# Two gated attention layers with output projections, the first using selected keys

A Trainium2 kernel in Tile, and a series of changes to it. Each change is traced through the code, then its result is given.

The kernel is unrolled over 484 units, each a quarter of one projection tile. `products` issues a unit's twelve hi/lo matmuls, and later stages of each tile and head run as hooks of later units, after that unit's products. PE and SP issue in program order throughout. Activation, DVE and Pool do so only until unit 46, after which ready work may be reordered. Layer 0 first picks 128 keys per query with `dve.max` and `match_replace` rounds that wait in `fill`, and `to_mask` opens its attention. Each head's scores, softmax, transposition and value product end in `gate` and `rest`, which write the `bh` and `bl` tiles read by the output projection, and PSUM is split into three `s`, one `sm`, three `pj` and one `o` bank.

## The inputs

The reference program's inputs, by name, type and shape:

~~~text
x: float32 [1, 512, 2048]
a_norm: float32 [1, 2048]
a_w_in: float32 [1, 2048, 6224]
a_q_norm: float32 [1, 128]
a_k_norm: float32 [1, 128]
a_w_out: float32 [1, 2048, 2048]
b_norm: float32 [1, 2048]
b_w_in: float32 [1, 2048, 5120]
b_q_norm: float32 [1, 128]
b_k_norm: float32 [1, 128]
b_w_out: float32 [1, 2048, 2048]
c_norm: float32 [0, 2048]
c_w_in: float32 [0, 2048, 12288]
c_gn: float32 [0, 4096]
c_w_out: float32 [0, 4096, 2048]
d_norm: float32 [0, 2048]
d_w_in: float32 [0, 2048, 8208]
d_f_bias: float32 [0, 16]
d_q_norm: float32 [0, 128]
d_k_norm: float32 [0, 128]
d_w_out: float32 [0, 2048, 2048]
~~~

## The kernel

This version passes the check below.

~~~python
from contextlib import ExitStack
from types import SimpleNamespace
import numpy as np
import concourse.bass as bass
import concourse.tile as tile
from concourse import mybir
from concourse.masks import make_identity
F32 = mybir.dt.float32
F32R = mybir.dt.float32r
BF = mybir.dt.bfloat16
AF = mybir.ActivationFunctionType
OP = mybir.AluOpType
PSUM = bass.MemoryType.PSUM
DRAM = bass.MemoryType.DRAM
P = 128
T = 512
D = 2048
KT = D // P
NQ = T // P
HEADS = 16
GROUP = 4
IDXH = 16
KEEP = 128
EPS = 1e-6
NEG = -1e30
GONE = -3e38
BASE = {1: 0, 0: 2, 2: 3, 3: 6}
QOFF = {qt: b * P for qt, b in BASE.items()}
BANK = {3: (0, 0), 2: (1, 0), 0: (1, 384), 1: (2, 0)}
BLK = 32
class Tile:
    def __init__(self, name, src, X, done, cols=P, t0=0, single=False):
        self.name, self.src, self.X, self.done, self.cols, self.t0 = name, src, X, done, cols, t0
        self.single = single
        self.raw = [None] * 4
        self.cut = [None] * 4
        self.z = None
class Paced:
    def __init__(self, engine, per_column):
        self.engine, self.per_column, self.until = engine, per_column, 0.0
    def __getattr__(self, name):
        f = getattr(self.engine, name)
        def issue(out, *args, **kw):
            n = int(np.prod(out.shape[1:])) if name != "max" else int(np.prod(args[0].shape[1:]))
            self.until += 0.07 + self.per_column * n
            return f(out, *args, **kw)
        return issue
    def slot(self, t):
        self.until = max(self.until, t)
class Layer:
    def __init__(self, L, w, wo, X, qg, kg):
        self.L, self.w, self.wo, self.X, self.qg, self.kg = L, w, wo, X, qg, kg
        self.q, self.sc, self.g, self.B, self.V, self.K = {}, {}, {}, {}, {}, {}
        self.qslot = {}
        self.head = 0
        self.slot = -10
        self.open = True
def build(tc, a):
    nc = tc.nc
    ctx = ExitStack()
    pool = lambda name, bufs=1, **k: ctx.enter_context(tc.tile_pool(name=name, bufs=bufs, **k))
    cp = pool("const")
    ap = pool("acts")
    bp = pool("branch")
    wp = pool("weights")
    kp = pool("work")
    dp = pool("dram", space=DRAM)
    pp = pool("psum", space=PSUM)
    E = mybir.EngineType
    ctx.enter_context(tc.manual_schedule(engines={E.PE, E.SP}))
    opening = ExitStack()
    opening.enter_context(tc.manual_schedule(engines={E.Activation, E.DVE, E.Pool}))
    def t512(tag, name, dt=F32, bufs=None, p=None, cols=T):
        return (p or kp).tile([P, cols], dt, tag=tag, name=name, **({"bufs": bufs} if bufs else {}))
    def tmp(name):
        return t512("t", name, bufs=5)
    def small(tag, name, bufs=2):
        return kp.tile([P, NQ], F32, tag=tag, name=name, bufs=bufs)
    def ps(tag, name, bufs):
        return pp.tile([P, T], F32, tag=tag, name=name, bufs=bufs)
    pss = lambda name: ps("s", name, 3)
    psm = lambda name: ps("sm", name, 1)
    units = []
    hooks = {}
    fill = []
    now = [0]
    SPLIT = 2
    def later(k, f, first=False):
        fs = hooks.setdefault(now[0] + k, [])
        fs.insert(0 if first else len(fs), f)
    def at(slot, f):
        hooks.setdefault(slot, []).append(f)
    OPENING = 46
    SLOT, SPARE = 2.6, 0.5
    dve, gps = Paced(nc.vector, 1.05e-3), Paced(nc.gpsimd, 2.1e-3)
    loads = []
    def plan_loads():
        seen = {}
        for i, (t, q) in enumerate(units):
            key = (t.name, q if t.single else q // 2)
            if key not in seen:
                seen[key] = len(loads)
                loads.append([t, q, 1 if t.single else 2, i])
            loads[seen[key]][3] = i
    RAW = 3
    issued = [0]
    def load(upto, most=99):
        while most and issued[0] < len(loads) and (issued[0] < RAW or loads[issued[0] - RAW][3] <= upto):
            t, q, m, _ = loads[issued[0]]
            raw = wp.tile([P, 4 * m, t.cols], F32, tag="raw", name=f"raw_{t.name}_{q}", bufs=RAW)
            src = t.src.rearrange("p (k n) -> p k n", n=t.cols)
            nc.sync.dma_start(raw, src[:, 4 * q:4 * (q + m)])
            for k in range(m):
                t.raw[q + k] = raw[:, 4 * k:4 * k + 4]
            issued[0] += 1
            most -= 1
    def split(i):
        if i >= len(units):
            return
        t, q = units[i]
        hi = wp.tile([P, 4, t.cols], F32R, tag="whi", name=f"whi_{t.name}_{q}", bufs=3)
        lo = wp.tile([P, 4, t.cols], F32R, tag="wlo", name=f"wlo_{t.name}_{q}", bufs=3)
        r = t.raw[q]
        nc.scalar.copy(hi, r)
        eng = gps if fill else dve
        eng.tensor_tensor(lo, r, hi.bitcast(F32), op=OP.subtract)
        t.cut[q] = (hi, lo)
    def products(i):
        t, q = units[i]
        if q == 0:
            t.z = ps("pj", f"z_{t.name}", 3)
        hi, lo = t.cut[q]
        o = t.z[:t.cols, :T - t.t0]
        for k in range(4):
            kt = 4 * q + k
            xh, xl = (x[:, t.t0:] for x in t.X[kt])
            nc.tensor.matmul(o, lhsT=hi[:, k], rhs=xh, start=kt == 0, stop=False)
            nc.tensor.matmul(o, lhsT=hi[:, k], rhs=xl, start=False, stop=False)
            nc.tensor.matmul(o, lhsT=lo[:, k], rhs=xh, start=False, stop=kt == KT - 1)
        if q == 3:
            t.done(t.z)
    def add(t, quarters=range(4)):
        units.extend((t, q) for q in quarters)
    gains = cp.tile([P, 2 * KT + 4], F32, name="gains")
    ident = cp.tile([P, P], F32, name="ident")
    make_identity(nc, ident)
    ones = cp.tile([P, 1], F32, name="ones")
    dve.memset(ones, 1.0)
    ones_bf = cp.tile([P, 1], BF, name="ones_bf")
    dve.memset(ones_bf, 1.0)
    mhalf = cp.tile([P, NQ], F32, name="mhalf")
    dve.memset(mhalf, -0.5)
    cos = cp.tile([P, T], F32, name="cos")
    sin = cp.tile([P, T], F32, name="sin")
    mask = cp.tile([P, 1280], BF, name="mask")
    def colsum(sq, name):
        t = psm(name)
        for j in range(NQ):
            nc.tensor.matmul(t[:, j:j + 1], lhsT=sq[:, j * P:(j + 1) * P], rhs=ones, start=True, stop=True)
        return t[:, :NQ]
    def bcast(col, name):
        t = psm(name)
        for j in range(NQ):
            nc.tensor.transpose(t[:, j * P:(j + 1) * P], col[:, j:j + 1].to_broadcast([P, P]), ident)
        return t
    def cut_hi(hi, src):
        nc.scalar.copy(hi, src)
    def cut_lo(lo, src, hi):
        dve.tensor_tensor(lo, src, hi.bitcast(F32), op=OP.subtract)
    def layer_stats(Y, ssum):
        L = Y.L
        s = colsum(ssum, f"ss{L}")
        def columns():
            ms = small("ms", f"ms{L}", 1)
            dve.tensor_scalar(ms, s, 1.0 / D, EPS, op0=OP.mult, op1=OP.add)
            Y.rc = small("rc", f"rc{L}", 1)
            gps.tensor_tensor(Y.rc, ms, mhalf, op=OP.pow)
            Y.ce = small("ce", f"ce{L}", 1)
            dve.tensor_scalar(Y.ce, ms, EPS, None, op0=OP.mult)
            Y.cq = small("cq", f"cq{L}", 1)
            dve.tensor_scalar(Y.cq, ms, EPS * P, None, op0=OP.mult)
        def rows():
            b = bcast(Y.rc, f"rb{L}")
            def keep():
                Y.rstd = cp.tile([P, T], F32, tag="rstd", name=f"rstd{L}")
                nc.scalar.copy(Y.rstd, b)
            later(1, keep)
        later(1, columns)
        later(2, rows)
    def rope(z, g, name):
        t1 = tmp(f"t1_{name}")
        t2 = tmp(f"t2_{name}")
        dve.scalar_tensor_tensor(t1, z, g, cos, op0=OP.mult, op1=OP.mult)
        for o, i in ((0, 64), (64, 0)):
            dve.scalar_tensor_tensor(t2[o:o + 64], z[i:i + 64], g[i:i + 64], sin[i:i + 64],
                                           op0=OP.mult, op1=OP.mult)
        dve.tensor_tensor(t1, t1, t2, op=OP.add)
        return t1
    def square(z, name):
        sq = t512("sq", f"sq_{name}", bufs=1)
        nc.scalar.activation(sq, z, AF.Square)
        return sq
    class Norm:
        def __init__(self, z, name):
            self.name = name
            self.sq = square(z, name)
            self.b = [t512(f"b{i}", f"b{i}_{name}", BF, bufs=1) for i in range(3)]
            nc.scalar.copy(self.b[0], self.sq)
        def middle(self):
            dve.tensor_tensor(self.sq, self.sq, self.b[0], op=OP.subtract)
            nc.scalar.copy(self.b[1], self.sq)
            dve.tensor_tensor(self.b[2], self.sq, self.b[1], op=OP.subtract)
        def sums(self):
            t = psm(f"cs_{self.name}")
            for j in range(NQ):
                for i in range(3):
                    nc.tensor.matmul(t[:, j:j + 1], lhsT=self.b[i][:, j * P:(j + 1) * P], rhs=ones_bf,
                                     start=i == 0, stop=i == 2)
            return t[:, :NQ]
    def k_tile(Y, g):
        n = f"k{Y.L}_{g}"
        early = Y.L == 0 and g == 1
        v = SimpleNamespace()
        def s1():
            v.n = Norm(v.z, n)
            v.r = rope(v.z, Y.kg, n)
        def s2():
            v.n.middle()
        def s2b():
            v.s = v.n.sums()
        def s3():
            u = small("u", f"u_{n}")
            dve.scalar_tensor_tensor(u, v.s, 1.0 / P, Y.ce, op0=OP.mult, op1=OP.add)
            v.rk = small("rk", f"rk_{n}", 1)
            gps.tensor_tensor(v.rk, u, mhalf, op=OP.pow)
        def s4():
            v.b = bcast(v.rk, f"b_{n}")
        def s5():
            dve.tensor_tensor(v.r, v.r, v.b, op=OP.mult)
            p, th, tl = (bp, "bh15", "bl15") if early else (kp, "kh", "kl")
            kh = t512(th, f"kh_{n}", F32R, p=p)
            kl = t512(tl, f"kl_{n}", F32R, p=p)
            cut_hi(kh, v.r)
            Y.K[g] = (kh, kl)
        def s6():
            cut_lo(Y.K[g][1], v.r, Y.K[g][0])
        def done(z):
            v.z = z
            for k, f in ((1, s1), (2, s2), (3, s2b), (4, s3), (5, s4), (6, s5), (7, s6)):
                later(k, f)
        add(Tile(n, Y.w[16 + g], Y.X, done))
    def v_tile(Y, g):
        n = f"v{Y.L}_{g}"
        early = Y.L == 0 and g == 1
        v = SimpleNamespace()
        def s1():
            v.t = tmp(f"vt_{n}")
            dve.tensor_tensor(v.t, v.z, Y.rstd, op=OP.mult)
        def s2():
            v.p = psm(f"tv_{n}")
            for j in range(NQ):
                nc.tensor.transpose(v.p[:, j * P:(j + 1) * P], v.t[:, j * P:(j + 1) * P], ident)
        def s3():
            p, th, tl = (bp, "bh14", "bl14") if early else (kp, "vh", "vl")
            vh = t512(th, f"vh_{n}", F32R, p=p)
            vl = t512(tl, f"vl_{n}", F32R, p=p)
            cut_hi(vh, v.p)
            cut_lo(vl, v.p, vh)
            Y.V[g] = (vh, vl)
        def done(z):
            v.z = z
            for k, f in ((1, s1), (2, s2), (3, s3)):
                later(k, f)
        add(Tile(n, Y.w[20 + g], Y.X, done))
    def q_tile(Y, h):
        n = f"q{Y.L}_{h}"
        early = Y.L == 0 and h < 8
        v = SimpleNamespace()
        def s1():
            v.n = Norm(v.z, n)
            v.r = rope(v.z, Y.qg, n)
        def s2b():
            v.s = v.n.sums()
        def s2():
            v.n.middle()
            p, th, tl = (bp, f"bh{9 - h % 4}", f"bl{9 - h % 4}") if early else (kp, "qh", "ql")
            qh = t512(th, f"qh_{n}", F32R, p=p)
            ql = t512(tl, f"ql_{n}", F32R, p=p)
            cut_hi(qh, v.r)
            cut_lo(ql, v.r, qh)
            Y.q[h] = (qh, ql)
        def s3():
            u = small("u", f"u_{n}")
            dve.tensor_tensor(u, v.s, Y.cq, op=OP.add)
            sc = small("sc", f"sc_{n}", 6)
            gps.tensor_tensor(sc, u, mhalf, op=OP.pow)
            Y.sc[h] = sc
        def done(z):
            v.z = z
            Y.qslot[h] = now[0]
            for k, f in ((1, s1), (2, s2), (3 + early, s2b), (4 + early, s3)):
                later(k, f)
        add(Tile(n, Y.w[h], Y.X, done))
    def g_tile(Y, h):
        n = f"g{Y.L}_{h}"
        early = Y.L == 0 and h < 8
        v = SimpleNamespace()
        def s1():
            v.gz = tmp(f"gz_{n}")
            dve.tensor_tensor(v.gz, v.z, Y.rstd, op=OP.mult)
            v.th = tmp(f"th_{n}")
            nc.scalar.activation(v.th, v.gz, AF.Tanh, scale=0.5)
        def s2():
            if early:
                u = t512(f"b{'hl'[h % 2]}{11 - h % 4 // 2}", f"gu_{n}", p=bp)
            else:
                u = t512("gu", f"gu_{n}", bufs=2)
            dve.scalar_tensor_tensor(u, v.th, 1.0, v.gz, op0=OP.add, op1=OP.mult)
            Y.g[h] = u
        def done(z):
            v.z = z
            later(1, s1)
            later(2, s2)
        add(Tile(n, Y.w[24 + h], Y.X, done))
    QT = (3, 2, 0, 1)
    def attend(Y, h):
        n = f"{Y.L}_{h}"
        qh, ql = Y.q.pop(h)
        kh, kl = Y.K[h // GROUP]
        v = SimpleNamespace()
        banks = [pss(f"s{i}_{n}") for i in range(3)]
        part = {qt: banks[b][:, c:c + (qt + 1) * P] for qt, (b, c) in BANK.items()}
        for qt in QT:
            w = (qt + 1) * P
            tok = slice(qt * P, qt * P + P)
            nc.tensor.matmul(part[qt], lhsT=qh[:, tok], rhs=kh[:, :w], start=True, stop=False)
            nc.tensor.matmul(part[qt], lhsT=qh[:, tok], rhs=kl[:, :w], start=False, stop=False)
            nc.tensor.matmul(part[qt], lhsT=ql[:, tok], rhs=kh[:, :w], start=False, stop=True)
        def soft():
            v.S = t512("S", f"S{n}", cols=1280)
            v.sm = small("sm", f"sm{n}", 1)
            sc = Y.sc.pop(h)
            mx = small("mx", f"mx{n}", 1)
            nb = small("nb", f"nb{n}", 1)
            for qt in QT:
                off, w, c = QOFF[qt], (qt + 1) * P, slice(qt, qt + 1)
                s = v.S[:, off:off + w]
                dve.tensor_tensor_reduce(s, part[qt], mask[:, off:off + w], op0=OP.add, op1=OP.max,
                                               scale=1.0, scalar=GONE, accum_out=mx[:, c])
                dve.scalar_tensor_tensor(nb[:, c], mx[:, c], -1.0, sc[:, c], op0=OP.mult, op1=OP.mult)
                nc.scalar.activation(s, s, AF.Exp, bias=nb[:, c], scale=sc[:, c], accum_out=v.sm[:, c])
        def norm():
            ri = small("ri", f"ri{n}", 1)
            dve.reciprocal(ri, v.sm)
            for qt in QT:
                r = v.S[:, QOFF[qt]:QOFF[qt] + (qt + 1) * P]
                nc.scalar.activation(r, r, AF.Copy, scale=ri[:, qt:qt + 1])
        def turn():
            u = t512("ph", f"u{n}", cols=1280)
            for j in range(4):
                src = v.S.rearrange("p (t j a) -> p j t a", j=4, a=BLK)[:, j]
                dve.transpose(u.rearrange("p (j t b) -> p j t b", j=4, b=BLK)[:, j], src)
            v.u = u
            v.t = t512("S", f"pt{n}", cols=1280)
        def move(js):
            for j in js:
                for i in range(4):
                    nc.sync.dma_start(v.t[BLK * j:BLK * j + BLK, 320 * i:320 * i + 320],
                                      v.u[BLK * i:BLK * i + BLK, 320 * j:320 * j + 320])
        def cuts(hi, lo):
            if 0 in hi:
                v.ph = t512("ph", f"ph{n}", F32R, cols=1280)
                v.pl = t512("pl", f"pl{n}", F32R, cols=1280)
            for i in hi:
                o = slice(640 * i, 640 * i + 640)
                cut_hi(v.ph[:, o], v.t[:, o])
            for i in lo:
                o = slice(640 * i, 640 * i + 640)
                cut_lo(v.pl[:, o], v.t[:, o], v.ph[:, o])
        def pv():
            vh, vl = Y.V[h // GROUP]
            v.o = ps("o", f"o{n}", 1)
            o = v.o.rearrange("p (q i b) -> p q i b", q=NQ, b=BLK)
            hi, lo = (x.rearrange("p (i t b) -> p t i b", i=4, b=BLK) for x in (v.ph, v.pl))
            runs = ((0, slice(0, 3, 2), slice(BASE[0], BASE[2] + 1, 1)),
                    (0, slice(1, 4, 2), slice(BASE[1], BASE[3] + 1, 6)),
                    (1, slice(1, 4), slice(BASE[1] + 1, BASE[3] + 2, 3)),
                    (2, slice(2, 4), slice(BASE[2] + 2, BASE[3] + 3, 3)),
                    (3, slice(3, 4), slice(BASE[3] + 3, BASE[3] + 4)))
            for c, (l, r) in enumerate(((vh, hi), (vl, hi), (vh, lo))):
                for m, (kt, q, t) in enumerate(runs):
                    nc.tensor.matmul(o[:, q], lhsT=l[:, kt * P:kt * P + P], rhs=r[:, t],
                                     start=m == 0 and c == 0, stop=m == 4 and c == 2)
        def gate():
            v.og = tmp(f"og{n}")
            dve.scalar_tensor_tensor(v.og, v.o, 0.5, Y.g.pop(h), op0=OP.mult, op1=OP.mult)
            bh = t512(f"bh{h}", f"bh{n}", F32R, p=bp)
            cut_hi(bh, v.og)
            bl = t512(f"bl{h}", f"bl{n}", F32R, p=bp)
            Y.B[h] = (bh, bl)
        def rest():
            cut_lo(Y.B[h][1], v.og, Y.B[h][0])
        later(1, soft, True)
        for k, f in ((2, norm), (2, turn), (3, lambda: move((0, 1))), (4, lambda: move((2, 3))),
                     (7, lambda: cuts((0, 1), (0, 1))), (9, pv), (10, gate), (11, rest)):
            later(k, f)
    def maybe_attend(Y):
        h = Y.head
        apart = 7 if h >= HEADS - 2 or (Y.L == 0 and h < 12) else 8
        if h < HEADS and Y.open and h in Y.qslot and now[0] >= Y.qslot[h] + 4 and now[0] >= Y.slot + apart:
            Y.head, Y.slot = h + 1, now[0]
            attend(Y, h)
    def mixer_tiles(Y):
        for g in range(HEADS // GROUP):
            k_tile(Y, g)
            v_tile(Y, g)
            for h in range(GROUP * g, GROUP * g + GROUP):
                q_tile(Y, h)
                if h % GROUP:
                    g_tile(Y, h - 1)
            g_tile(Y, h)
    def out_tiles(Y, evac):
        ts = []
        for n in range(KT):
            ts.append(Tile(f"o{Y.L}_{n}", Y.wo[n], Y.B, lambda z, n=n: evac(n, z), single=n < 3))
        for t in ts[:3]:
            add(t, range(3))
        for t in ts[:3]:
            add(t, (3,))
        for t in ts[3:]:
            add(t)
    X0, X1 = {}, {}
    A = Layer(0, a["w_a"], a["w_ao"], X0, gains[:, 32:33], gains[:, 33:34])
    B = Layer(1, a["w_b"], a["w_bo"], X1, gains[:, 34:35], gains[:, 35:36])
    A.open = False
    xs = [t512(f"b{'hl'[kt % 2]}{kt // 2}", f"x{kt}", p=bp) for kt in range(KT)]
    def take(X, kt, x, g, L):
        xh = t512(f"xh{kt}", f"xh{L}_{kt}", F32R, p=ap)
        xl = t512(f"xl{kt}", f"xl{L}_{kt}", F32R, p=ap)
        nc.scalar.activation(xh, x, AF.Copy, scale=g)
        dve.scalar_tensor_tensor(xl, x, g, xh.bitcast(F32), op0=OP.mult, op1=OP.subtract)
        X[kt] = (xh, xl)
    ssum = t512("S", "ssum0", cols=1280)[:, :T]
    def x_square(kt):
        if kt == 0:
            nc.scalar.activation(ssum, xs[kt], AF.Square)
        else:
            sq = square(xs[kt], f"x{kt}")
            gps.tensor_tensor(ssum, ssum, sq, op=OP.add)
    cosi = t512("bh15", "cosi", p=bp)
    sini = t512("bl15", "sini", p=bp)
    KH = t512("bh14", "KH", F32R, p=bp)
    KL = t512("bl14", "KL", F32R, p=bp)
    wi = t512("bh13", "wi", p=bp)
    wc = t512("bl8", "wc", p=bp)[:, :NQ * IDXH].rearrange("p (j h) -> p j h", h=IDXH)
    acc = {qt: t512(tag, f"acc{qt}", p=bp) for qt, tag in ((1, "bl13"), (2, "bh12"), (3, "bl12"))}
    NI = T - P
    def key_tile():
        v = SimpleNamespace()
        def s1():
            v.k2 = tmp("ki2")
            for o, i in ((0, 32), (32, 0)):
                nc.scalar.copy(v.k2[o:o + 32], v.z[i:i + 32])
            nc.scalar.copy(wi[:16], v.z[64:80])
            v.kr = tmp("kir")
            dve.tensor_tensor(v.kr[:64], v.z[:64], cosi[:64], op=OP.mult)
            dve.tensor_tensor(v.k2[:64], v.k2[:64], sini[:64], op=OP.mult)
            dve.tensor_tensor(v.kr[:64], v.kr[:64], v.k2[:64], op=OP.add)
        def s2():
            for o in (0, 64):
                nc.scalar.copy(KH[o:o + 64], v.kr[:64])
            v.t = psm("wt")
            for j in range(1, NQ):
                nc.tensor.transpose(v.t[:, 16 * j:16 * j + 16], wi[:16, j * P:(j + 1) * P], ident[:16, :16])
        def s3():
            for o in (0, 64):
                dve.tensor_tensor(KL[o:o + 64], v.kr[:64], KH[:64].bitcast(F32), op=OP.subtract)
            dve.tensor_copy(wc[:, 1:], v.t[:, 16:64].rearrange("p (j h) -> p j h", h=16))
        def done(z):
            v.z = z
            for k, f in ((1, s1), (2, s2), (3, s3)):
                later(k, f)
        return Tile("idx", a["w_idx"], X0, done, cols=80, single=True)
    def index_tile(j):
        v = SimpleNamespace()
        def s1():
            v.sw = tmp(f"sw{j}")
            for o, i in ((0, 32), (32, 0), (64, 96), (96, 64)):
                nc.scalar.copy(v.sw[o:o + 32, :NI], v.z[i:i + 32, :NI])
            v.r = tmp(f"qir{j}")
            dve.tensor_tensor(v.r[:, :NI], v.z[:, :NI], cosi[:, P:], op=OP.mult)
        def s2():
            dve.tensor_tensor(v.sw[:, :NI], v.sw[:, :NI], sini[:, P:], op=OP.mult)
            gps.tensor_tensor(v.r[:, :NI], v.r[:, :NI], v.sw[:, :NI], op=OP.add)
        def s3():
            v.Q = []
            for b in range(2):
                s = slice(64 * b, 64 * b + 64)
                Q = t512(f"b{'hl'[b]}{11 - j % 2}", f"Q{2 * j + b}", F32R, p=bp)
                nc.scalar.copy(Q[s, :NI], v.r[s, :NI])
                v.Q.append(Q)
        def s4():
            for b in range(2):
                s = slice(64 * b, 64 * b + 64)
                o = slice(64 - 64 * b, 128 - 64 * b)
                dve.tensor_tensor(v.Q[b][o, :NI], v.r[s, :NI], v.Q[b][s, :NI].bitcast(F32),
                                        op=OP.subtract)
        def score(b):
            v.b = {}
            for qt in (3, 2, 1):
                w = (qt + 1) * P
                S = v.b[qt] = pss(f"is{2 * j + b}_{qt}")
                lt = v.Q[b][:, (qt - 1) * P:qt * P]
                nc.tensor.matmul(S[:, :w], lhsT=lt, rhs=KH[:, :w], start=True, stop=False)
                nc.tensor.matmul(S[:, :w], lhsT=lt, rhs=KL[:, :w], start=False, stop=True)
        def gather(b):
            h = 2 * j + b
            for qt in (3, 2, 1):
                w = (qt + 1) * P
                rel = tmp(f"rel{h}_{qt}")
                c = wc[:, qt, h:h + 1]
                nc.scalar.activation(rel[:, :w], v.b[qt][:, :w], AF.Relu)
                if h == 0:
                    dve.tensor_scalar(acc[qt][:, :w], rel[:, :w], c, None, op0=OP.mult)
                else:
                    dve.scalar_tensor_tensor(acc[qt][:, :w], rel[:, :w], c, acc[qt][:, :w],
                                                   op0=OP.mult, op1=OP.add)
        def done(z):
            v.z = z
            for k, f in ((1, s1), (2, s2), (3, s3), (4, s4), (6, lambda: score(0)),
                         (7, lambda: (gather(0), score(1))), (8, lambda: gather(1))):
                later(k, f)
            if j == IDXH // 2 - 1:
                later(8, scale)
        return Tile(f"qi{j}", a["w_a"][40 + j], X0, done, t0=P, single=j == 0)
    m8 = {}
    def scale():
        for qt in (1, 2, 3):
            m8[qt] = t512(f"b{'hlh'[qt - 1]}{5 - qt // 3}", f"m8_{qt}", p=bp)[:, :8]
        c = small("u", "rc2")
        dve.tensor_scalar(c, A.rc, 1.0 / 32, None, op0=OP.mult)
        for qt in (3, 2, 1):
            w = (qt + 1) * P
            s = acc[qt][:, :w]
            dve.scalar_tensor_tensor(c[:, qt:qt + 1], A.rc[:, qt:qt + 1], 1.0, c[:, qt:qt + 1],
                                           op0=OP.mult, op1=OP.mult)
            dve.scalar_tensor_tensor(s, s, c[:, qt:qt + 1], A.rstd[:, :w], op0=OP.mult, op1=OP.mult)
            d = acc[qt][:, qt * P:w]
            gps.affine_select(d, d, pattern=[[-1, P]], base=0, channel_multiplier=1,
                                    compare_op=OP.is_ge, fill=NEG)
        for r in range(KEEP // 8):
            for qt in (3, 2, 1):
                fill.append(lambda qt=qt: best(qt))
            for qt in (3, 2, 1):
                fill.append(lambda qt=qt: strike(qt))
        for qt in (3, 2, 1):
            fill.append(lambda qt=qt: to_mask(qt))
    def best(qt):
        dve.max(m8[qt], acc[qt][:, :(qt + 1) * P])
    def strike(qt):
        s = acc[qt][:, :(qt + 1) * P]
        dve.match_replace(s, m8[qt], s, GONE)
    def to_mask(qt):
        w = (qt + 1) * P
        dve.tensor_scalar(mask[:, QOFF[qt]:QOFF[qt] + w], acc[qt][:, :w], GONE / 2, NEG,
                                op0=OP.is_gt, op1=OP.mult)
        if qt == 1:
            A.open = True
    def causal(qt):
        w = (qt + 1) * P
        m = mask[:, QOFF[qt]:QOFF[qt] + w]
        nc.gpsimd.memset(m, 0.0)
        gps.affine_select(m, m, pattern=[[-1, w]], base=qt * P, channel_multiplier=1,
                                compare_op=OP.is_ge, fill=NEG)
    h1 = dp.tile([KT, P, T], F32, name="h1")
    ssum1 = []
    def residual(src, n, L):
        res = tmp(f"res{L}_{n}")
        nc.sync.dma_start(res, src[n])
        return res
    res = {}
    def evac0(n, z):
        def s1():
            r = res.pop((0, n))
            dve.tensor_tensor(r, z, r, op=OP.add)
            nc.sync.dma_start(h1[n], r)
            take(X1, n, r, gains[:, KT + n:KT + n + 1], 1)
            if n == 0:
                ssum1.append(t512("S", "ssum1", cols=1280)[:, :T])
                nc.scalar.activation(ssum1[0], r, AF.Square)
            else:
                sq = square(r, f"h{n}")
                gps.tensor_tensor(ssum1[0], ssum1[0], sq, op=OP.add)
        later(1, s1)
        if n == KT - 1:
            later(4, lambda: layer_stats(B, ssum1[0]))
    def evac1(n, z):
        def s1():
            r = res.pop((1, n))
            w = T // 2 if n == KT - 1 else T
            for c in range(0, T, w):
                dve.tensor_tensor(r[:, c:c + w], z[:, c:c + w], r[:, c:c + w], op=OP.add)
                nc.sync.dma_start(a["out"][n][:, c:c + w], r[:, c:c + w])
        later(1, s1)
    first = (key_tile(), index_tile(0))
    for q in range(4):
        for t in first:
            add(t, (q,))
    for j in range(1, IDXH // 2):
        add(index_tile(j))
    mixer_tiles(A)
    first_out = len(units)
    out_tiles(A, evac0)
    second = len(units)
    mixer_tiles(B)
    second_out = len(units)
    out_tiles(B, evac1)
    for L, start, src in ((0, first_out, a["xT"]), (1, second_out, h1)):
        for i in range(start, start + 4 * KT):
            t, q = units[i]
            if q == 2:
                n = int(t.name.split("_")[1])
                at(i, lambda n=n, L=L, src=src: res.__setitem__((L, n), residual(src, n, L)))
    for qt in (1, 2, 3):
        at(first_out + 20 + qt, lambda qt=qt: causal(qt))
    for kt in range(KT):
        at(9 + 7 * kt // 4, lambda kt=kt: x_square(kt))
    at(38, lambda: layer_stats(A, ssum))
    plan_loads()
    def load_x(q):
        for kt in range(4 * q, 4 * q + 4):
            nc.sync.dma_start(xs[kt], a["xT"][kt])
    def take_x(q):
        for kt in range(4 * q, 4 * q + 4):
            take(X0, kt, xs[kt], gains[:, kt:kt + 1], 0)
    idle = t512("bh9", "idle", BF, p=bp)
    dve.memset(idle, 0.0)
    cold = ps("o", "cold", 1)
    for _ in range(9):
        nc.tensor.matmul(cold, lhsT=idle[:, :P], rhs=idle, start=True, stop=True)
    load(-1, 1)
    nc.sync.dma_start(gains, a["gains"])
    load_x(0)
    load(-1, 2)
    load_x(1)
    causal(0)
    split(0)
    take_x(0)
    split(1)
    for i in range(len(units)):
        now[0] = i
        if i == OPENING:
            opening.close()
        dve.slot(i * SLOT)
        gps.slot(i * SLOT)
        if i in (2, 4):
            take_x(i // 2 + 1)
        split(i + SPLIT)
        if i == 0:
            take_x(1)
        if i in (0, 1):
            load(i + SPLIT, 1)
            load_x(i + 2)
        load(i + SPLIT)
        if i == 1:
            for n, t in (("cosi", cosi), ("sini", sini), ("cos", cos), ("sin", sin)):
                nc.sync.dma_start(t, a[n])
        products(i)
        maybe_attend(A if i < second else B)
        pending = hooks.get(i, [])
        while pending:
            pending.pop(0)()
        while fill and dve.until < (i + 1) * SLOT - SPARE:
            fill.pop(0)()
    for i in sorted(k for k in hooks if k >= len(units)):
        now[0] = i
        maybe_attend(B)
        for f in hooks[i]:
            f()
    ctx.close()
def _rope_tables(d, copies):
    inv = 10000.0 ** (-np.arange(0, d, 2, dtype=np.float32) / np.float32(d))
    ang = np.arange(T, dtype=np.float32)[None, :] * inv.astype(np.float32)[:, None]
    c, s = np.cos(ang).astype(np.float32), np.sin(ang).astype(np.float32)
    cos = np.concatenate([c, c] * copies)
    by_source = np.concatenate([s, -s] * copies)
    by_target = np.concatenate([-s, s] * copies)
    return cos, by_source, by_target
def _tiles(w, width=P):
    k, n = w.shape
    return np.ascontiguousarray(
        w.reshape(k // P, P, n // width, width).transpose(2, 1, 0, 3)).reshape(n // width, P, (k // P) * width)
def kernel(**inputs):
    import concourse.bacc as bacc
    from concourse.bass_utils import run_bass_kernel_spmd
    i = {k: np.asarray(v) for k, v in inputs.items()}
    wa = i["a_w_in"][0]
    cos, sin, _ = _rope_tables(128, 1)
    cosi, _, sini = _rope_tables(64, 2)
    gains = np.concatenate([i["a_norm"][0].reshape(KT, P).T, i["b_norm"][0].reshape(KT, P).T,
                            i["a_q_norm"][0][:, None], i["a_k_norm"][0][:, None],
                            i["b_q_norm"][0][:, None], i["b_k_norm"][0][:, None]], axis=1)
    arrays = {
        "xT": np.ascontiguousarray(i["x"][0].T).reshape(KT, P, T),
        "gains": np.ascontiguousarray(gains),
        "w_a": _tiles(wa[:, :6144]),
        "w_idx": _tiles(wa[:, 6144:], 80)[0],
        "w_ao": _tiles(i["a_w_out"][0]),
        "w_b": _tiles(i["b_w_in"][0]),
        "w_bo": _tiles(i["b_w_out"][0]),
        "cos": cos, "sin": sin, "cosi": cosi, "sini": sini,
    }
    nc = bacc.Bacc("TRN2", target_bir_lowering=False, num_devices=1)
    a = {k: nc.dram_tensor(k, v.shape, mybir.dt.from_np(v.dtype), kind="ExternalInput").ap()
         for k, v in arrays.items()}
    a["out"] = nc.dram_tensor("out", (KT, P, T), F32, kind="ExternalOutput").ap()
    with tile.TileContext(nc) as tc:
        build(tc, a)
    r = run_bass_kernel_spmd(nc, [arrays], core_ids=[0])
    out = np.asarray(r.results[0]["out"])
    return np.ascontiguousarray(out.reshape(D, T).T).reshape(1, T, D)
~~~

## The check

Each version is built for the chip and then run in the instruction-level simulator with its race detector on. The run must end, and the outputs must be finite and agree with the reference within bounds. A version can fail by a data race (a PSUM bank conflict among them), a semaphore race, a deadlock, NaN or inf, wrong values, a read of memory that it has not written, or a refusal by the build. The simulator fills memory that was never written with NaN and refuses most reads of bytes that still belong to an earlier tile. Tile gives a tile its slot at its first write; tiles of one tag take their slots in the order in which the code first writes them, while other ready work may be reordered; a deadlock over slots is found when the kernel is built.

## Change 1, to the kernel above

~~~diff
--- before.py
+++ after.py
@@ -298,7 +298,7 @@
         def done(z):
             v.z = z
             Y.qslot[h] = now[0]
-            for k, f in ((1, s1), (2, s2), (3 + early, s2b), (4 + early, s3)):
+            for k, f in ((1, s1), (2, s2), (4, s2b), (5, s3)):
                 later(k, f)
         add(Tile(n, Y.w[h], Y.X, done))
     def g_tile(Y, h):
@@ -362,11 +362,13 @@
                 dve.transpose(u.rearrange("p (j t b) -> p j t b", j=4, b=BLK)[:, j], src)
             v.u = u
             v.t = t512("S", f"pt{n}", cols=1280)
-        def move(js):
-            for j in js:
-                for i in range(4):
-                    nc.sync.dma_start(v.t[BLK * j:BLK * j + BLK, 320 * i:320 * i + 320],
-                                      v.u[BLK * i:BLK * i + BLK, 320 * j:320 * j + 320])
+        def leave():
+            v.d = dp.tile([4, BLK, 1280], F32, tag="turned", name=f"d{n}", bufs=2)
+            nc.sync.dma_start(v.d.rearrange("i a f -> (i a) f"), v.u)
+        def back():
+            for j in range(4):
+                nc.sync.dma_start(v.t[BLK * j:BLK * j + BLK].rearrange("a (i f) -> a i f", i=4),
+                                  v.d[:, :, 320 * j:320 * j + 320].rearrange("i a f -> a i f"))
         def cuts(hi, lo):
             if 0 in hi:
                 v.ph = t512("ph", f"ph{n}", F32R, cols=1280)
@@ -401,13 +403,13 @@
         def rest():
             cut_lo(Y.B[h][1], v.og, Y.B[h][0])
         later(1, soft, True)
-        for k, f in ((2, norm), (2, turn), (3, lambda: move((0, 1))), (4, lambda: move((2, 3))),
-                     (7, lambda: cuts((0, 1), (0, 1))), (9, pv), (10, gate), (11, rest)):
+        for k, f in ((2, norm), (2, turn), (3, leave), (4, back),
+                     (6, lambda: cuts((0, 1), (0, 1))), (9, pv), (10, gate), (11, rest)):
             later(k, f)
     def maybe_attend(Y):
         h = Y.head
-        apart = 7 if h >= HEADS - 2 or (Y.L == 0 and h < 12) else 8
-        if h < HEADS and Y.open and h in Y.qslot and now[0] >= Y.qslot[h] + 4 and now[0] >= Y.slot + apart:
+        apart = 7 if h >= HEADS - 3 or (Y.L == 0 and h < 12) else 8
+        if h < HEADS and Y.open and h in Y.qslot and now[0] >= Y.qslot[h] + 5 and now[0] >= Y.slot + apart:
             Y.head, Y.slot = h + 1, now[0]
             attend(Y, h)
     def mixer_tiles(Y):
~~~

The change replaces the sixteen block DMAs of move with a trip through the DRAM tile v.d, runs cuts earlier, and adjusts q_tile stages and head spacing. Two things are to be checked: whether back delivers to v.t the blocks that move delivered, reading v.d only after leave, and whether rest for the last head precedes the first product that reads bl15.

`leave` stores row 32i+a of `v.u` as `v.d[i, a]`. `back` writes `v.d[i, a, 320j+f]` to partition 32j+a, column 320i+f of `v.t`, which is the block that `move` copied from `v.u[BLK * i:BLK * i + BLK, 320 * j:320 * j + 320]`. The partition stays in dim 0 of the SBUF side. The Trainium skill's DMA page says that one queue does not order two dependent DMAs; here `v.d` is a pool tile, so its read-after-write becomes a semaphore wait before `back`. `cuts` at +6 comes after `back` at +4 and reads the whole of `v.t`.

The first product with `bl15` is unit 205, quarter 3 of output tile 0. The 99 entries of `fill` take 46.8 µs of `dve` time and mixer work under 35, out of 114 µs in slots 43 to 86, so `A.open` is set by 87 and head 11 runs by 164. `Y.qslot[12]` is 167, so head 12 runs at 172. Spacing 7 from `HEADS - 3` gives 179, 186 and 193. `rest` is issued at 204. Layer 1 has 428 against 429.

Verdict: it passes the check.

Result: the version passed the check.

## Change 2, to the kernel above

~~~diff
--- before.py
+++ after.py
@@ -322,7 +322,7 @@
             later(1, s1)
             later(2, s2)
         add(Tile(n, Y.w[24 + h], Y.X, done))
-    QT = (3, 2, 0, 1)
+    QT = (3, 0, 2, 1)
     def attend(Y, h):
         n = f"{Y.L}_{h}"
         qh, ql = Y.q.pop(h)
@@ -330,12 +330,16 @@
         v = SimpleNamespace()
         banks = [pss(f"s{i}_{n}") for i in range(3)]
         part = {qt: banks[b][:, c:c + (qt + 1) * P] for qt, (b, c) in BANK.items()}
-        for qt in QT:
-            w = (qt + 1) * P
+        def score(qt, c):
             tok = slice(qt * P, qt * P + P)
-            nc.tensor.matmul(part[qt], lhsT=qh[:, tok], rhs=kh[:, :w], start=True, stop=False)
-            nc.tensor.matmul(part[qt], lhsT=qh[:, tok], rhs=kl[:, :w], start=False, stop=False)
-            nc.tensor.matmul(part[qt], lhsT=ql[:, tok], rhs=kh[:, :w], start=False, stop=True)
+            (l, r) = ((qh, kh), (qh, kl), (ql, kh))[c]
+            nc.tensor.matmul(part[qt], lhsT=l[:, tok], rhs=r[:, :(qt + 1) * P], start=c == 0, stop=c == 2)
+        for c in range(3):
+            score(3, c)
+            score(0, c)
+        for qt in (2, 1):
+            for c in range(3):
+                score(qt, c)
         def soft():
             v.S = t512("S", f"S{n}", cols=1280)
             v.sm = small("sm", f"sm{n}", 1)
~~~

The change interleaves the score matmuls of query tiles 3 and 0 in attend, then issues tiles 2 and 1, and reorders QT to match. Two things are to be checked: whether no start=True matmul clears written-bits of a group still accumulating in the same bank, and whether the finished sums of part[0] stay intact in banks[1] until soft reads them.

`BANK` puts tile 3 in `banks[0]`, tile 2 in columns 0 to 383 of `banks[1]`, tile 0 in columns 384 to 511 of `banks[1]`, and tile 1 in `banks[2]`. Each `s` tile is 512 fp32 values, one 2 KiB bank. While `score(3, c)` and `score(0, c)` alternate, the two open groups lie in different banks. The Trainium skill's PSUM page says that a `first_mm` matmul clears bits only in the bank it writes, so neither clears the other's. Tile 2 has not begun when tile 0 starts. Tile 0 has issued its third product, with `stop=c == 2`, before `score(2, 0)` starts, and matmuls complete in program order.

`score(2, 0)` does clear the bits of all of `banks[1]`, including columns 384 to 511. Bits are cleared there, not data, and tile 2's three matmuls write only 384 columns. No later matmul of this head addresses part[0]. `soft` reads it with `tensor_tensor_reduce` after the matmuls it depends on, and the next `s` tile in that slot waits for this reader. Each tile still sums the same three products.

Verdict: it passes the check.

Result: the version passed the check.

## Change 3, on top of change 1

~~~diff
--- before.py
+++ after.py
@@ -246,7 +246,7 @@
             cut_lo(Y.K[g][1], v.r, Y.K[g][0])
         def done(z):
             v.z = z
-            for k, f in ((1, s1), (2, s2), (3, s2b), (4, s3), (5, s4), (6, s5), (7, s6)):
+            for k, f in ((1, s1), (2, s2), (4, s2b), (5, s3), (6, s4), (7, s5), (8, s6)):
                 later(k, f)
         add(Tile(n, Y.w[16 + g], Y.X, done))
     def v_tile(Y, g):
@@ -408,7 +408,7 @@
             later(k, f)
     def maybe_attend(Y):
         h = Y.head
-        apart = 7 if h >= HEADS - 3 or (Y.L == 0 and h < 12) else 8
+        apart = 7 if h >= HEADS - 2 or (Y.L == 0 and h < 12) else 8
         if h < HEADS and Y.open and h in Y.qslot and now[0] >= Y.qslot[h] + 5 and now[0] >= Y.slot + apart:
             Y.head, Y.slot = h + 1, now[0]
             attend(Y, h)
~~~

The change runs k_tile's stages from s2b onward one slot later and limits the shorter head spacing at the end to the last two heads. Two things are to be checked: whether k_tile's broadcast and v_tile's transposes can follow each other through the single sm buffer, and whether rest writes bl15 before the first output-projection product that reads it.

For a k tile done at slot d, `s4` now runs at d+6. The v tile is done at d+4, so its `s2` also runs at d+6, behind `s4` in the hook list. The first write of `tv` waits until the broadcast's reader, `dve.tensor_tensor(v.r, v.r, v.b, op=OP.mult)`, frees `sm`. That reader needs only `v.r` and transposes already ahead on PE, so PE resumes and this place holds.

`Y.qslot[12]` is 167, so `now[0] >= Y.qslot[h] + 5` holds head 12 until 172. `fill` drains by slot 87, so nothing delays it further. Head 13 fails both `h >= HEADS - 2` and `h < 12`, so it takes spacing 8: 180. Heads 14 and 15 follow at 187 and 194.

For head 15, `gate` at 204 enters the still unwritten `bl` in `Y.B`, and `rest` is a hook of 205. `products(205)`, quarter 3 of output tile 0, is issued before those hooks and reads `bl15` as `xl`. Those bytes still belong to the `kl` that `k_tile(Y, 1)` put there. No write to them lies between, so the product would take stale data.

Verdict: it reads memory that it has not written, or goes out of bounds.

Result: the version read memory that it had not written, or went out of bounds.

~~~text
RuntimeError: Attempt to read data for sbuf tensor bl0_15_6525 (id: 1163) accessed memory that's potentially conflicting with
  - kl_k0_1_2746 (line 74, 
~~~
